# Semaphore waits around the expert loop: the SiLU buffer's reuse guard, and the zero-filled first scatter

A Trainium2 kernel in raw Bass, reviewed for correctness before it was run.

## The reference

~~~python
import jax, jax.numpy as jnp
from jax import lax
import numpy as np
D_MODEL = 1024
BATCH = 1
SEQ = 256
DEPTH = 2
N_A_LAYERS = DEPTH // 2
RET_HEADS = D_MODEL // 256
RET_DK = 256
RET_DV = 512
RET_CHUNK = 128
ATT_HEADS = D_MODEL // 128
ATT_HD = 128
MOBA_BLOCK = 256
MOBA_TOPK = 3
MOBA_QCHUNK = 16
D_FF = 2816
N_EXPERTS = 8
MOE_TOP_K = 2
D_FF_EXPERT = 3584
ALPHA = (2 * DEPTH) ** 0.25
BETA = (8 * DEPTH) ** -0.25
LN_EPS = 1e-5
GN_EPS = 1e-6
NEG_INF = -1e30
kernel_name = 'hybrid_retnet_moba_yoco_moe'
def layer_norm(x, g, b):
    xf = x.astype(jnp.float32)
    mu = jnp.mean(xf, -1, keepdims=True)
    var = jnp.mean(jnp.square(xf - mu), -1, keepdims=True)
    return ((xf - mu) * lax.rsqrt(var + LN_EPS) * g + b).astype(x.dtype)
def swiglu(x, w_in, w_out):
    gate, up = jnp.split(x @ w_in, 2, axis=-1)
    return (jax.nn.silu(gate) * up) @ w_out
def moe_swiglu(x, router, w_in, w_out):
    B, T, D = x.shape
    xt = x.reshape(B * T, D)
    logits = (xt @ router).astype(jnp.float32)
    top_v, top_i = lax.top_k(logits, MOE_TOP_K)
    top_w = jax.nn.softmax(top_v, axis=-1)
    gates = jnp.sum(jax.nn.one_hot(top_i, N_EXPERTS, dtype=jnp.float32) * top_w[..., None], axis=1)
    out = jnp.zeros_like(xt)
    for e in range(N_EXPERTS):
        out = out + gates[:, e:e + 1].astype(x.dtype) * swiglu(xt, w_in[e], w_out[e])
    return out.reshape(B, T, D)
def retention(x, w_in, gn_g, gn_b, w_out):
    B, T, _ = x.shape
    H, DK, DV, C = RET_HEADS, RET_DK, RET_DV, RET_CHUNK
    n = T // C
    q, k, v, g = jnp.split(x @ w_in, [H * DK, 2 * H * DK, 2 * H * DK + H * DV], axis=-1)
    def to_chunks(t, d):
        return t.astype(jnp.float32).reshape(B, n, C, H, d).transpose(1, 0, 3, 2, 4)
    qc = to_chunks(q, DK)
    kc = to_chunks(k * DK ** -0.5, DK)
    vc = to_chunks(v, DV)
    lg = jnp.log1p(-jnp.exp2(-5.0 - jnp.arange(H, dtype=jnp.float32)))
    i = jnp.arange(C)
    rel = i[:, None] - i[None, :]
    inner_decay = jnp.where(rel >= 0, jnp.exp(jnp.maximum(rel, 0) * lg[:, None, None]), 0.0)
    q_decay = jnp.exp((i + 1) * lg[:, None])[..., None]
    k_decay = jnp.exp((C - 1 - i) * lg[:, None])[..., None]
    chunk_decay = jnp.exp(C * lg)[:, None, None]
    def step(state, inp):
        qi, ki, vi = inp
        att = jnp.einsum('bhid,bhjd->bhij', qi, ki) * inner_decay
        y = (jnp.einsum('bhij,bhjv->bhiv', att, vi)
             + jnp.einsum('bhid,bhdv->bhiv', qi * q_decay, state))
        state = state * chunk_decay + jnp.einsum('bhjd,bhjv->bhdv', ki * k_decay, vi)
        return state, y
    s0 = jnp.zeros((B, H, DK, DV), jnp.float32)
    _, ys = lax.scan(step, s0, (qc, kc, vc))
    y = ys.transpose(1, 0, 3, 2, 4).reshape(B, T, H, DV)
    mu = jnp.mean(y, -1, keepdims=True)
    var = jnp.mean(jnp.square(y - mu), -1, keepdims=True)
    yn = ((y - mu) * lax.rsqrt(var + GN_EPS)).reshape(B, T, H * DV) * gn_g + gn_b
    return (jax.nn.silu(g) * yn.astype(x.dtype)) @ w_out
def shared_kv(h, kv_w):
    B, T, _ = h.shape
    k, v = jnp.split(h @ kv_w, 2, axis=-1)
    nb = -(-T // MOBA_BLOCK)
    pad = nb * MOBA_BLOCK - T
    def to_heads(t):
        t = t.reshape(B, T, ATT_HEADS, ATT_HD).transpose(0, 2, 1, 3)
        return jnp.pad(t, ((0, 0), (0, 0), (0, pad), (0, 0)))
    kp, vp = to_heads(k), to_heads(v)
    k_mean = kp.reshape(B, ATT_HEADS, nb, MOBA_BLOCK, ATT_HD).mean(axis=3)
    return kp, vp, k_mean
def moba_attention(x, w_q, w_out, kp, vp, k_mean):
    B, T, _ = x.shape
    H, HD, BL = ATT_HEADS, ATT_HD, MOBA_BLOCK
    nb = k_mean.shape[2]
    ks = min(MOBA_TOPK, nb)
    scale = HD ** -0.5
    slopes = jnp.exp2(-8.0 / H * (jnp.arange(H, dtype=jnp.float32) + 1.0))
    q = (x @ w_q).reshape(B, T, H, HD).transpose(0, 2, 1, 3)
    gate = jnp.einsum('bhtd,bhnd->bhtn', q, k_mean).astype(jnp.float32)
    qblk = jnp.arange(T) // BL
    past = jnp.arange(nb)[None, :] < qblk[:, None]
    _, sel = lax.top_k(jnp.where(past, gate, NEG_INF), ks)
    kb = kp.reshape(B, H, nb, BL, HD)
    vb = vp.reshape(B, H, nb, BL, HD)
    gather = jax.vmap(jax.vmap(lambda blocks, ix: blocks[ix]))
    offs = jnp.arange(BL)
    def attend(c):
        t0 = c * MOBA_QCHUNK
        blk = t0 // BL
        tq = t0 + jnp.arange(MOBA_QCHUNK)
        qc = lax.dynamic_slice_in_dim(q, t0, MOBA_QCHUNK, axis=2)
        ic = lax.dynamic_slice_in_dim(sel, t0, MOBA_QCHUNK, axis=2)
        kg, vg = gather(kb, ic), gather(vb, ic)
        sg = jnp.einsum('bhqd,bhqnkd->bhqnk', qc, kg).astype(jnp.float32) * scale
        kpos = ic[..., None] * BL + offs
        dist_g = (tq[None, None, :, None, None] - kpos).astype(jnp.float32)
        sg = sg - slopes[None, :, None, None, None] * dist_g
        sg = jnp.where((ic < blk)[..., None], sg, NEG_INF)
        ko = lax.dynamic_slice_in_dim(kp, blk * BL, BL, axis=2)
        vo = lax.dynamic_slice_in_dim(vp, blk * BL, BL, axis=2)
        so = jnp.einsum('bhqd,bhkd->bhqk', qc, ko).astype(jnp.float32) * scale
        opos = blk * BL + offs
        dist_o = (tq[:, None] - opos[None, :]).astype(jnp.float32)
        so = so - slopes[None, :, None, None] * dist_o[None, None]
        so = jnp.where((opos[None, :] <= tq[:, None])[None, None], so, NEG_INF)
        s_all = jnp.concatenate([sg.reshape(B, H, MOBA_QCHUNK, ks * BL), so], axis=-1)
        p = jax.nn.softmax(s_all, axis=-1).astype(vp.dtype)
        pg = p[..., :ks * BL].reshape(B, H, MOBA_QCHUNK, ks, BL)
        po = p[..., ks * BL:]
        return (jnp.einsum('bhqnk,bhqnkd->bhqd', pg, vg)
                + jnp.einsum('bhqk,bhkd->bhqd', po, vo))
    outs = lax.map(attend, jnp.arange(T // MOBA_QCHUNK))
    o = outs.transpose(1, 0, 3, 2, 4).reshape(B, T, H * HD)
    return o @ w_out
def setup_inputs(seed: int = 0) -> dict:
    key = jax.random.key(seed)
    ks = jax.random.split(key, 16)
    D = D_MODEL
    n_a = N_A_LAYERS
    n_b = DEPTH - n_a
    n_dense = (DEPTH + 1) // 2
    n_moe = DEPTH // 2
    qk_w = RET_HEADS * RET_DK
    v_w = RET_HEADS * RET_DV
    def nrm(k, shape, scale):
        return jax.random.normal(k, shape, jnp.float32) * scale
    x = nrm(ks[0], (BATCH, SEQ, D), 1.0)
    ln_g = 1.0 + nrm(ks[1], (DEPTH, 2, D), 0.02)
    ln_b = nrm(ks[2], (DEPTH, 2, D), 0.02)
    col_scale = jnp.concatenate([jnp.ones((2 * qk_w,), jnp.float32),
                                 jnp.full((v_w,), BETA, jnp.float32),
                                 jnp.ones((v_w,), jnp.float32)])
    ret_w_in = nrm(ks[3], (n_a, D, 2 * qk_w + 2 * v_w), D ** -0.5) * col_scale
    ret_gn_g = 1.0 + nrm(ks[4], (n_a, v_w), 0.02)
    ret_gn_b = nrm(ks[5], (n_a, v_w), 0.02)
    ret_w_out = nrm(ks[6], (n_a, v_w, D), BETA * v_w ** -0.5)
    kv_scale = jnp.concatenate([jnp.ones((D,), jnp.float32), jnp.full((D,), BETA, jnp.float32)])
    kv_w = nrm(ks[7], (D, 2 * ATT_HEADS * ATT_HD), D ** -0.5) * kv_scale
    moba_w_q = nrm(ks[8], (n_b, D, ATT_HEADS * ATT_HD), D ** -0.5)
    moba_w_out = nrm(ks[9], (n_b, ATT_HEADS * ATT_HD, D), BETA * D ** -0.5)
    ffn_w_in = nrm(ks[10], (n_dense, D, 2 * D_FF), D ** -0.5)
    ffn_w_out = nrm(ks[11], (n_dense, D_FF, D), BETA * D_FF ** -0.5)
    moe_router = nrm(ks[12], (n_moe, D, N_EXPERTS), D ** -0.5)
    moe_w_in = nrm(ks[13], (n_moe, N_EXPERTS, D, 2 * D_FF_EXPERT), D ** -0.5)
    moe_w_out = nrm(ks[14], (n_moe, N_EXPERTS, D_FF_EXPERT, D), BETA * D_FF_EXPERT ** -0.5)
    return {'x': x, 'ln_g': ln_g, 'ln_b': ln_b,
            'ret_w_in': ret_w_in, 'ret_gn_g': ret_gn_g, 'ret_gn_b': ret_gn_b, 'ret_w_out': ret_w_out,
            'kv_w': kv_w, 'moba_w_q': moba_w_q, 'moba_w_out': moba_w_out,
            'ffn_w_in': ffn_w_in, 'ffn_w_out': ffn_w_out,
            'moe_router': moe_router, 'moe_w_in': moe_w_in, 'moe_w_out': moe_w_out}
def reference(x, ln_g, ln_b, ret_w_in, ret_gn_g, ret_gn_b, ret_w_out, kv_w, moba_w_q, moba_w_out,
              ffn_w_in, ffn_w_out, moe_router, moe_w_in, moe_w_out):
    h = x
    kp = vp = k_mean = None
    for layer in range(DEPTH):
        if layer < N_A_LAYERS:
            mix = retention(h, ret_w_in[layer], ret_gn_g[layer], ret_gn_b[layer], ret_w_out[layer])
        else:
            j = layer - N_A_LAYERS
            mix = moba_attention(h, moba_w_q[j], moba_w_out[j], kp, vp, k_mean)
        h = layer_norm(ALPHA * h + mix, ln_g[layer, 0], ln_b[layer, 0])
        if layer % 2 == 0:
            f = swiglu(h, ffn_w_in[layer // 2], ffn_w_out[layer // 2])
        else:
            f = moe_swiglu(h, moe_router[layer // 2], moe_w_in[layer // 2], moe_w_out[layer // 2])
        h = layer_norm(ALPHA * h + f, ln_g[layer, 1], ln_b[layer, 1])
        if layer == N_A_LAYERS - 1:
            kp, vp, k_mean = shared_kv(h, kv_w)
    return h
_drawn_inputs = setup_inputs
def setup_inputs(seed=0):
    import zlib
    import numpy as np
    out = dict(_drawn_inputs(seed))
    spreads = {}
    factors = {'ret_gn_g': 7.605, 'ret_gn_b': 8.0}
    for name, (base, spread) in spreads.items():
        noise = np.random.default_rng([zlib.crc32(name.encode()), seed]).standard_normal(out[name].shape)
        drawn = base * np.exp(spread * noise) if base else spread * noise
        out[name] = __import__('jax').numpy.asarray(drawn.astype(out[name].dtype))
    for name, factor in factors.items():
        out[name] = (out[name] * factor).astype(out[name].dtype)
    return out
~~~

## The kernel before

This version passed the check below.

Parts that the change does not touch are left out, as marked.

~~~python
import math
from contextlib import ExitStack
import concourse.bass as bass
import concourse.mybir as mybir
ALU = mybir.AluOpType
ACT = mybir.ActivationFunctionType
AX = mybir.AxisListType
F32 = mybir.dt.float32
F32R = mybir.dt.float32r
U32 = mybir.dt.uint32
I32 = mybir.dt.int32
P = 128
BANK = 512
RAW = 6
SPLIT = 3
AHEAD = 3
UNIT = 2048
LN_EPS, GN_EPS = 1e-5, 1e-6
NEVER = 3e38
def build(nc, x, ln_g, ln_b, ret_w_in, ret_gn_g, ret_gn_b, ret_w_out, kv_w, moba_w_q, moba_w_out,
          ffn_w_in, ffn_w_out, moe_router, moe_w_in, moe_w_out, out):
    _, SEQ, D = x.shape
    T = SEQ // P
    KD = D // P
    DEPTH = ln_g.shape[0]
    ALPHA = (2 * DEPTH) ** 0.25
    RH = D // 256
    VW = ret_w_out.shape[1]
    DV = VW // RH
    RIN = ret_w_in.shape[2]
    AH = D // P
    FF = ffn_w_out.shape[1]
    FB = 256
    NFB = FF // FB
    EX = moe_router.shape[2]
    EFF = moe_w_out.shape[2]
    NEB = EFF // BANK
    assert T == 2 and KD == 8 and DV == BANK and NFB % 2 == 1 and EX == 8
    U_RET_IN = 0
    U_RET_OUT = U_RET_IN + RIN // BANK * 2
    U_FFN = U_RET_OUT + VW // P // 2
    U_KVQ = U_FFN + 3 * NFB
    U_ATT_OUT = U_KVQ + 3 * D // BANK * 2
    U_MOE = U_ATT_OUT + KD // 2
    JOB_UNITS = 6 * NEB
    assert JOB_UNITS % RAW == 0 and RAW % SPLIT == 0
    DR_XT = [0, 20, 24, 38]
    DR_PROJ = [4, 28]
    DR_QK = [16, 34]
# ... lines 50 to 61 left out
    XT_BANKS = [6, 7, 0, 1]
    PROJ_BANKS = [(2, 3), (4, 5), (0, 1)]
    FILLED_XT = [0, 12, 16, 28]
    FILLED_QK = [4, 20]
    LAST_SUM = [U_FFN - 1, U_KVQ - 1, U_MOE - 1]
    ctx = ExitStack()
    with ctx:
        def sem(name):
            return ctx.enter_context(nc.semaphore(name))
# ... lines 71 to 138 left out
        y_hi, _ = place("y_hi", [P, D], F32R)
        y_lo, _ = place("y_lo", [P, D], F32R)
        sel, _ = place("sel", [P, T, P], F32R)
        selT, _ = place("selT", [P, T * P], F32R)
        logits, _ = place("logits", [P, T, EX])
        top, _ = place("top", [P, T, 8])
# ... lines 145 to 154 left out
        ps = ctx.enter_context(nc.psum_tensor("ps", [P, 8, BANK], F32))
# ... lines 156 to 215 left out
        e_silu = sem("e_silu")
        e_mul = sem("e_mul")
        gT_done = sem("gT_done")
        gT_hi_done = sem("gT_hi_done")
        gT_lo_done = sem("gT_lo_done")
        y_hi_done = sem("y_hi_done")
        y_lo_done = sem("y_lo_done")
        selT_done = sem("selT_done")
        selT_ready = sem("selT_ready")
        scattered = sem("scattered")
        summed = sem("summed")
        dve_step = sem("dve_step")
        def number(u, r):
            return u + RAW * r
# ... lines 230 to 371 left out
        def _(act):
# ... lines 373 to 399 left out
            nc.scalar.activation(router_hi[:, :, :], router[:, :, :], ACT.Copy).then_inc(router_split, 1)
            drain_proj(U_RET_IN, RIN // BANK // 3, rows_flat)
            for g in range(0, 8, 2):
                act.wait_ge(filled, FILLED_QK[0] + g + 1)
                nc.scalar.activation(qkT[:, 4 * (g // 2):4 * (g // 2) + 4, 0:P], bank(XT_BANKS[g % 4], 4),
                                     ACT.Copy).then_inc(act_drained, 1)
            act.wait_ge(dve_drained, DR_QK[0])
            act.wait_ge(act_drained, DR_QK[0])
            for t in range(T):
                nc.scalar.activation(gated[:, :, t, :], gated[:, :, t, :], ACT.Silu).then_inc(silu_g, 1)
            for head in range(RH + 1):
                if head < RH:
                    act.wait_ge(gn_var, T * (head + 1))
                    nc.scalar.activation(gstd[:, :], gmv[:, :, 1], ACT.Sqrt, bias=eps[:, 1:2]).then_inc(gn_std, 1)
                if head >= 1:
                    for t in range(T):
                        act.wait_ge(zT_done, T * (head - 1) + t + 1)
                        nc.scalar.activation(zT_hi[:, 4 * (head - 1):4 * head, t * P:(t + 1) * P],
                                             bank(6 + t, 4), ACT.Copy).then_inc(zT_hi_done, 1)
            for u in range(U_RET_OUT, U_FFN):
                split_hi(act, u + AHEAD)
            norm_std(0)
            drain_xT(1)
            def silu_block(*u_up):
                unit_done(act, *u_up)
                nc.scalar.activation(act2[:, :, :], ps[:, 0:2, 0:FB], ACT.Silu).then_inc(f_silu, 1)
            def drain_fT(b):
                act.wait_ge(fT_done, b + 1)
                nc.scalar.activation(fT_hi[:, :, :], bank(6, 2), ACT.Copy).then_inc(fT_hi_done, 1)
            split_hi(act, U_FFN + AHEAD)
            silu_block(U_FFN + 1, 0)
            split_hi(act, U_FFN + 1 + AHEAD)
            with act.Fori(0, NFB // 2) as r:
                for half in range(2):
                    u = U_FFN + 2 + 3 * half + AHEAD
                    split_hi(act, u, r)
                    drain_fT(2 * r + half)
                    split_hi(act, u + 1, r)
                    silu_block(U_FFN + 3 + 3 * half, r)
                    split_hi(act, u + 2, r)
            drain_fT(NFB - 1)
            split_hi(act, U_KVQ - 1 + AHEAD)
            norm_std(1)
            drain_xT(2)
            drain_proj(U_KVQ, 2, kvq_flat)
            for g in range(0, 8, 2):
                act.wait_ge(filled, FILLED_QK[1] + g + 1)
                nc.scalar.activation(kqT[:, 4 * (g // 2):4 * (g // 2) + 4, 0:P], bank(XT_BANKS[g % 4], 4),
                                     ACT.Copy, scale=1.0 if g < 4 else P ** -0.5).then_inc(act_drained, 1)
            for t in range(T):
                for head in range(AH):
                    if head == 0:
                        act.wait_ge(max_ready, t + 1)
                    w = P * (t + 1)
                    nc.scalar.activation(prob[:, t, head, 0:w], prob[:, t, head, 0:w], ACT.Exp,
                                         bias=neg_max[:, t, head:head + 1],
                                         accum_out=psum_p[:, t, head:head + 1]).then_inc(p_exp, 1)
            for head in range(AH):
                if head % 2 == 0:
                    act.wait_ge(pT_done, head + 1)
                    nc.scalar.activation(pT[:, 0, :], ps[:, XT_BANKS[head % 4], 0:3 * P], ACT.Copy).then_inc(pT_act, 1)
                elif head >= 3:
                    act.wait_ge(o_done, (head - 1) // 2)
                    nc.scalar.activation(xT_hi[:, head - 3:head - 1, :], bank(2 + (head - 3) // 2, 2),
                                         ACT.Copy).then_inc(oT_hi_done, 1)
            act.wait_ge(o_done, AH // 2)
            nc.scalar.activation(xT_hi[:, AH - 2:AH, :], bank(1 + AH // 2, 2), ACT.Copy).then_inc(oT_hi_done, 1)
            for u in range(U_ATT_OUT, U_MOE):
                split_hi(act, u + AHEAD)
            norm_std(2)
            drain_xT(3)
            act.wait_ge(h_ready, T * 3)
            nc.scalar.activation(h_hi[:, :, :], h[:, :, :], ACT.Copy).then_inc(h_hi_done, 1)
            act.wait_ge(gap_ready, 1)
            nc.scalar.activation(two[:, 1, :], two[:, 0, :], ACT.Exp).then_inc(gap_exp, 1)
            def drain_xg(j):
                act.wait_ge(gathered, j + 1)
                nc.scalar.activation(xg_hi[:, :, :].rearrange("p k n -> p (k n)"),
                                     ps[:, 4:6, :].rearrange("p b n -> p (b n)"), ACT.Copy).then_inc(xg_hi_done, 1)
            def silu_e(n, u_gate, r):
                unit_done(act, u_gate, r)
                act.wait_ge(e_mul, n)
                nc.scalar.activation(act4[:, :], ps[:, 0, :], ACT.Silu).then_inc(e_silu, 1)
            def drain_gT(n):
                act.wait_ge(gT_done, n + 1)
                nc.scalar.activation(gT_hi[:, :, :], bank(6, 4), ACT.Copy).then_inc(gT_hi_done, 1)
            def job(j):
                split_hi(act, U_MOE + 3, NEB * j)
                silu_e(NEB * j, U_MOE + 1, NEB * j)
                split_hi(act, U_MOE + 4, NEB * j)
                split_hi(act, U_MOE + 5, NEB * j)
                split_hi(act, U_MOE + 6, NEB * j)
                act.wait_ge(selT_done, j + 1)
                nc.scalar.activation(selT[:, :], ps[:, 7, 0:T * P], ACT.Copy).then_inc(selT_ready, 1)
                with act.Fori(1, NEB) as b:
                    n = NEB * j + b
                    u = U_MOE - 2 + AHEAD
                    split_hi(act, u, n)
                    silu_e(n, U_MOE - 1, n)
                    drain_gT(n - 1)
                    for k in range(1, 6):
                        split_hi(act, u + k, n)
                drain_gT(NEB * j + NEB - 1)
                drain_xg(j + 1)
                split_hi(act, U_MOE + JOB_UNITS - 2 + AHEAD, NEB * j)
                unit_done(act, U_MOE + JOB_UNITS - 1, NEB * j)
                nc.scalar.activation(y_hi[:, :], ps[:, 2:4, :].rearrange("p b n -> p (b n)"), ACT.Copy).then_inc(y_hi_done, 1)
                split_hi(act, U_MOE + JOB_UNITS - 1 + AHEAD, NEB * j)
            drain_xg(0)
            with act.Fori(0, EX) as j:
                job(j)
            act.wait_ge(over_ready, 1)
            more = act.value_load(over[0:1, 0:1], min_val=0, max_val=1)
            with act.If(more > 0):
                with act.Fori(EX, 2 * EX) as j:
                    job(j)
            norm_std(3)
        @block.vector
        def _(dve):
            step = [0]
            def then(ins):
                step[0] += 1
                ins.then_inc(dve_step, 1)
                dve.wait_ge(dve_step, step[0])
            def lo_of(dst, src, hi):
                return nc.vector.tensor_tensor(dst, src, hi.bitcast(F32), ALU.subtract)
            def drain_xT(n):
                for g in range(4):
                    t, c = g // 2, 4 * (g % 2)
                    dve.wait_ge(act_drained, DR_XT[n] + g + 1)
                    lo_of(xT_lo[:, c:c + 4, t * P:(t + 1) * P], bank(XT_BANKS[g], 4),
                          xT_hi[:, c:c + 4, t * P:(t + 1) * P]).then_inc(dve_drained, 1)
            def drain_proj(u0, iters, dst):
                with dve.Fori(0, iters) as r:
                    for m in range(3):
                        split_lo(dve, u0 + 2 * m + AHEAD, r)
                        unit_done(dve, u0 + 2 * m + 1, r)
                        nc.vector.tensor_copy(dst[:, bass.ds((3 * r + m) * T * BANK + BANK, BANK)],
                                              ps[:, PROJ_BANKS[m][1], :]).then_inc(dve_drained, 1)
                        split_lo(dve, u0 + 2 * m + 1 + AHEAD, r)
            def norm(n):
                if n < 3:
                    unit_done(dve, LAST_SUM[n], 0)
                    for t in range(T):
                        nc.vector.scalar_tensor_tensor(out=h[:, t, :], in0=h[:, t, :], scalar=ALPHA,
                                                       in1=ps[:, 2 + 2 * t:4 + 2 * t, :].rearrange("p b n -> p (b n)"),
                                                       op0=ALU.mult, op1=ALU.add)\
                            .then_inc(dve_step, 1)
                        step[0] += 1
                    dve.wait_ge(dve_step, step[0])
                for t in range(T):
                    for k in range(2):
                        ins = nc.vector.bn_stats(stats[:, t, k, :], h[:, t, k * BANK:(k + 1) * BANK])
                    then(ins)
                    nc.vector.bn_aggr(mean_var[:, t, :], stats[:, t, :, :].rearrange("p k s -> p (k s)")).then_inc(ln_var, 1)
                dve.wait_ge(ln_landed[n], 32)
                for t in range(T):
                    dve.wait_ge(ln_std, T * n + t + 1)
                    then(nc.vector.reciprocal(rstd[:, t:t + 1], std[:, t:t + 1]))
                    then(nc.vector.scalar_tensor_tensor(out=h[:, t, :], in0=h[:, t, :], scalar=mean_var[:, t, 0:1],
                                                        in1=ln_gb[:, 0, :], op0=ALU.subtract, op1=ALU.mult))
                    nc.vector.scalar_tensor_tensor(out=h[:, t, :], in0=h[:, t, :], scalar=rstd[:, t:t + 1],
                                                   in1=ln_gb[:, 1, :], op0=ALU.mult, op1=ALU.add).then_inc(h_ready, 1)
            drain_xT(0)
            for u in range(AHEAD):
                split_lo(dve, u)
            drain_proj(U_RET_IN, RIN // BANK // 3, rows_flat)
            for g in range(1, 8, 2):
                dve.wait_ge(filled, FILLED_QK[0] + g + 1)
                nc.vector.tensor_copy(qkT[:, 4 * (g // 2):4 * (g // 2) + 4, P:2 * P],
                                      bank(XT_BANKS[g % 4], 4)).then_inc(dve_drained, 1)
            def decayed(head):
                dve.wait_ge(score_done, head + 1)
                if head == 0:
                    dve.wait_ge(decay_ready, 1)
                if head >= 2:
                    dve.wait_ge(ret_y, T * (head - 1))
                for a, b, c in ((0, SEQ, 0), (SEQ, SEQ + P, 0)):
# ... lines 578 to 604 left out
                    for t in range(T):
                        dve.wait_ge(zT_hi_done, T * (head - 1) + t + 1)
                        lo_of(zT_lo[:, 4 * (head - 1):4 * head, t * P:(t + 1) * P], bank(6 + t, 4),
                              zT_hi[:, 4 * (head - 1):4 * head, t * P:(t + 1) * P]).then_inc(zT_lo_done, 1)
            for u in range(U_RET_OUT, U_FFN):
                split_lo(dve, u + AHEAD)
            norm(0)
            drain_xT(1)
            def mul_block(b):
                dve.wait_ge(f_silu, b + 1)
                nc.vector.tensor_tensor(hid2[:, :, :], act2[:, :, :], ps[:, 0:2, FB:2 * FB], ALU.mult).then_inc(f_mul, 1)
            def drain_fT(b):
                dve.wait_ge(fT_hi_done, b + 1)
                lo_of(fT_lo[:, :, :], bank(6, 2), fT_hi[:, :, :]).then_inc(fT_lo_done, 1)
            split_lo(dve, U_FFN + AHEAD)
            mul_block(0)
            split_lo(dve, U_FFN + 1 + AHEAD)
            with dve.Fori(0, NFB // 2) as r:
                for half in range(2):
                    u = U_FFN + 2 + 3 * half + AHEAD
                    split_lo(dve, u, r)
                    drain_fT(2 * r + half)
                    split_lo(dve, u + 1, r)
                    mul_block(2 * r + half + 1)
                    split_lo(dve, u + 2, r)
            drain_fT(NFB - 1)
            split_lo(dve, U_KVQ - 1 + AHEAD)
            norm(1)
            drain_xT(2)
            drain_proj(U_KVQ, 2, kvq_flat)
            for g in range(1, 8, 2):
                dve.wait_ge(filled, FILLED_QK[1] + g + 1)
                nc.vector.tensor_scalar(kqT[:, 4 * (g // 2):4 * (g // 2) + 4, P:2 * P], bank(XT_BANKS[g % 4], 4),
                                        1.0 if g < 4 else P ** -0.5, None, ALU.mult).then_inc(dve_drained, 1)
            dve.wait_ge(tables, 5)
            for t in range(T):
                w = P * (t + 1)
                dve.wait_ge(s_done, t + 1)
                for head in range(AH):
                    s = ps[:, 2 + head // 4, (head % 4) * P:(head % 4 + 1) * P] if t == 0 else \
                        ps[:, 4 + head // 2, (head % 2) * SEQ:(head % 2 + 1) * SEQ]
                    ins = nc.vector.scalar_tensor_tensor(out=prob[:, t, head, 0:w], in0=past[:, t, 0:w],
                                                         scalar=-2.0 ** (-8.0 / AH * (head + 1)), in1=s,
                                                         op0=ALU.mult, op1=ALU.add)
                then(ins)
                nc.vector.tensor_reduce(neg_max[:, t, :], prob[:, t, :, 0:w], AX.X, ALU.max,
                                        negate=True).then_inc(max_ready, 1)
            for t in range(T):
                w = P * (t + 1)
                dve.wait_ge(p_exp, AH * (t + 1))
                then(nc.vector.reciprocal(inv_p[:, t, :], psum_p[:, t, :]))
                for head in range(AH):
                    nc.vector.tensor_scalar(prob[:, t, head, 0:w], prob[:, t, head, 0:w],
                                            inv_p[:, t, head:head + 1], None, ALU.mult).then_inc(p_ready, 1)
            for head in range(AH):
                if head % 2 == 1:
                    dve.wait_ge(pT_done, head + 1)
                    nc.vector.tensor_copy(pT[:, 1, :], ps[:, XT_BANKS[head % 4], 0:3 * P]).then_inc(pT_dve, 1)
                elif head >= 4:
                    dve.wait_ge(oT_hi_done, head // 2 - 1)
                    lo_of(xT_lo[:, head - 4:head - 2, :], bank(2 + (head - 4) // 2, 2),
                          xT_hi[:, head - 4:head - 2, :]).then_inc(oT_lo_done, 1)
            for pair in (AH // 2 - 2, AH // 2 - 1):
                dve.wait_ge(oT_hi_done, pair + 1)
                lo_of(xT_lo[:, 2 * pair:2 * pair + 2, :], bank(2 + pair, 2),
                      xT_hi[:, 2 * pair:2 * pair + 2, :]).then_inc(oT_lo_done, 1)
            for u in range(U_ATT_OUT, U_MOE):
                split_lo(dve, u + AHEAD)
            norm(2)
            dve.wait_ge(router_split, 1)
            nc.vector.tensor_tensor(router_lo[:, :, :], router[:, :, :], router_hi[:, :, :].bitcast(F32),
                                    ALU.subtract).then_inc(router_split, 1)
            drain_xT(3)
            dve.wait_ge(h_hi_done, 1)
            nc.vector.tensor_tensor(h_lo[:, :, :], h[:, :, :], h_hi[:, :, :].bitcast(F32),
                                    ALU.subtract).then_inc(h_split, 1)
            nc.vector.tensor_scalar(h[:, :, :], h[:, :, :], ALPHA, None, ALU.mult).then_inc(dve_step, 1)
            step[0] += 1
            nc.vector.memset(y_hi[:, :].bitcast(F32), 0.0).then_inc(dve_step, 1)
            nc.vector.memset(y_lo[:, :].bitcast(F32), 0.0).then_inc(dve_step, 1)
            nc.vector.memset(selT[:, :].bitcast(F32), 0.0).then_inc(dve_step, 1)
            nc.vector.memset(gate_of[:, :, 0:1], 0.0).then_inc(dve_step, 1)
            nc.vector.memset(slot_of[:, :, 2 * EX:2 * EX + 1], -1.0).then_inc(dve_step, 1)
            step[0] += 5
            dve.wait_ge(logit_done, 1)
            then(nc.vector.tensor_copy(logits[:, :, :], ps[:, 2, 0:T * EX].rearrange("p (t e) -> p t e", t=T)))
            for t in range(T):
                then(nc.vector.max(top[:, t, :], logits[:, t, :]))
                then(nc.vector.max_index(top_i[:, t, :], top[:, t, :], logits[:, t, :]))
            nc.vector.tensor_tensor(two[:, 0, :], top[:, :, 1], top[:, :, 0], ALU.subtract).then_inc(gap_ready, 1)
            then(nc.vector.tensor_copy(top_f[:, :, :], top_i[:, :, 0:2]))
            for k in range(2):
                for t in range(T):
                    then(nc.vector.tensor_scalar(hot[:, k, t, :], iota_slot[:, 0:EX], top_f[:, t, k:k + 1], None,
                                                 ALU.is_equal))
            nc.vector.tensor_tensor(member[:, :, :], hot[:, 0, :, :], hot[:, 1, :, :], ALU.add).then_inc(member_ready, 1)
            dve.wait_ge(gap_exp, 1)
            then(nc.vector.tensor_scalar(two[:, 2, :], two[:, 1, :], 1.0, None, ALU.add))
            then(nc.vector.reciprocal(two[:, 2, :], two[:, 2, :]))
            then(nc.vector.tensor_tensor(two[:, 3, :], two[:, 1, :], two[:, 2, :], ALU.mult))
            for t in range(T):
                then(nc.vector.tensor_scalar(hot_w[:, t, :], hot[:, 1, t, :], two[:, 3, t:t + 1], None, ALU.mult))
                for k in range(2):
                    then(nc.vector.scalar_tensor_tensor(out=gate_of[:, t, 1 + k * EX:1 + (k + 1) * EX],
                                                        in0=hot[:, 0, t, :], scalar=two[:, 2, t:t + 1],
                                                        in1=hot_w[:, t, :], op0=ALU.mult, op1=ALU.add))
            dve.wait_ge(rank_done, 1)
            for t in range(T):
                then(nc.vector.scalar_tensor_tensor(out=slot_of[:, t, 0:EX], in0=ps[:, 6, t * EX:(t + 1) * EX],
                                                    scalar=1.0, in1=member[:, t, :], op0=ALU.add, op1=ALU.mult))
            then(nc.vector.tensor_scalar(slot_of[:, :, 0:EX], slot_of[:, :, 0:EX], -1.0, None, ALU.add))
            then(nc.vector.tensor_scalar(slot_of[:, :, EX:2 * EX], slot_of[:, :, 0:EX], -float(P), None, ALU.add))
            then(nc.vector.tensor_reduce(most[:, :], ps[:, 6, T * EX:(T + 1) * EX], AX.X, ALU.max))
            nc.vector.tensor_scalar(over[:, :], most[:, :], float(P), None, ALU.is_gt).then_inc(over_ready, 1)
            def select(j):
                for t in range(T):
                    ins = nc.vector.tensor_scalar(sel[:, t, :], iota_slot[:, :], slot_of[:, t, bass.ds(j, 1)], None,
                                                  ALU.is_equal)
                ins.then_inc(sel_ready, 1)
            def drain_xg(j):
                dve.wait_ge(gathered, j + 1)
                nc.vector.tensor_copy(xg_lo[:, :, :].rearrange("p k n -> p (k n)"),
                                      ps[:, 0:2, :].rearrange("p b n -> p (b n)")).then_inc(xg_lo_done, 1)
            def mul_e(n, u_up, r):
                unit_done(dve, u_up, r)
                dve.wait_ge(e_silu, n + 1)
                nc.vector.tensor_tensor(hid4[:, :], act4[:, :], ps[:, 1, :], ALU.mult).then_inc(e_mul, 1)
            def drain_gT(n):
                dve.wait_ge(gT_hi_done, n + 1)
                lo_of(gT_lo[:, :, :], bank(6, 4), gT_hi[:, :, :]).then_inc(gT_lo_done, 1)
            def add_scattered(j, t):
                dve.wait_ge(scattered, T * j + t + 1)
                nc.vector.scalar_tensor_tensor(out=h[:, t, :], in0=ps[:, 4:6, :].rearrange("p b n -> p (b n)"),
                                               scalar=gate_of[:, t, bass.ds(j, 1)], in1=h[:, t, :],
                                               op0=ALU.mult, op1=ALU.add).then_inc(summed, 1)
            def job(j):
                split_lo(dve, U_MOE + 3, NEB * j)
                add_scattered(j, 0)
                split_lo(dve, U_MOE + 4, NEB * j)
                split_lo(dve, U_MOE + 5, NEB * j)
                mul_e(NEB * j, U_MOE + 3, NEB * j)
                split_lo(dve, U_MOE + 6, NEB * j)
                add_scattered(j, 1)
                dve.wait_ge(selT_done, j + 1)
                select(j + 1)
                with dve.Fori(1, NEB) as b:
                    n = NEB * j + b
                    u = U_MOE - 2 + AHEAD
                    split_lo(dve, u, n)
                    split_lo(dve, u + 1, n)
                    drain_gT(n - 1)
                    split_lo(dve, u + 2, n)
                    mul_e(n, U_MOE + 1, n)
                    for k in range(3, 6):
                        split_lo(dve, u + k, n)
                drain_gT(NEB * j + NEB - 1)
                drain_xg(j + 1)
                split_lo(dve, U_MOE + JOB_UNITS - 2 + AHEAD, NEB * j)
                dve.wait_ge(y_hi_done, j + 1)
                lo_of(y_lo[:, :], ps[:, 2:4, :].rearrange("p b n -> p (b n)"), y_hi[:, :]).then_inc(y_lo_done, 1)
                split_lo(dve, U_MOE + JOB_UNITS - 1 + AHEAD, NEB * j)
            select(0)
            drain_xg(0)
# ... lines 768 to 771 left out
            with dve.If(more > 0):
                with dve.Fori(EX, 2 * EX) as j:
                    job(j)
            jobs = EX + EX * more
            for t in range(T):
                add_scattered(jobs, t)
                dve.wait_ge(summed, T * jobs + t + 1)
            norm(3)
        @block.tensor
        def _(pe):
# ... lines 782 to 944 left out
                v = slice((head % 4) * P, (head % 4 + 1) * P)
                pe.matmul(o, kvq[:, 2 + head // 4, 0, v], pT[:, head % 2, 0:SEQ], start=True, stop=False,
                          skip_group_check=True)
                last = pe.matmul(o[:, P:SEQ], kvq[:, 2 + head // 4, 1, v], pT[:, head % 2, SEQ:SEQ + P],
                                 start=False, stop=True, skip_group_check=True)
                if head % 2 == 1:
                    last.then_inc(o_done, 1)
            pe.wait_ge(oT_lo_done, AH // 2)
            for i in range(KD // 2):
                out_product(U_ATT_OUT + i, 0, xT_hi[:, 2 * i:2 * i + 2], xT_lo[:, 2 * i:2 * i + 2],
                            i == 0, i == KD // 2 - 1)
            transposes_x(3)
            pe.wait_ge(router_split, 2)
            for t in range(T):
                tok = slice(t * P, (t + 1) * P)
                for k in range(KD):
                    last = passes(ps[:, 2, t * EX:(t + 1) * EX], xT_hi[:, k, tok], xT_lo[:, k, tok],
                                  router_hi[:, k, :], router_lo[:, k, :], k == 0, k == KD - 1)
            last.then_inc(logit_done, 1)
            pe.wait_ge(member_ready, 1)
            pe.wait_ge(tables, 5)
            pe.matmul(ps[:, 6, 0:EX], before[:, :], member[:, 0, :], start=True, stop=True)
            for c, second in enumerate((before, ones)):
                at = slice((c + 1) * EX, (c + 2) * EX)
                pe.matmul(ps[:, 6, at], ones[:, :], member[:, 0, :], start=True, stop=False)
                last = pe.matmul(ps[:, 6, at], second[:, :], member[:, 1, :], start=False, stop=True)
            last.then_inc(rank_done, 1)
            def gather(j):
                pe.wait_ge(sel_ready, j + 1)
                for b0, src in ((4, h_hi), (0, h_lo)):
                    for k in range(KD):
                        for t in range(T):
                            last = pe.matmul(ps[:, b0 + k // 4, (k % 4) * P:(k % 4 + 1) * P],
                                             src[:, t, k * P:(k + 1) * P], sel[:, t, :],
                                             start=(t == 0), stop=(t == T - 1))
                last.then_inc(gathered, 1)
            def scatter(j, t):
                for half in range(2):
                    n = slice(half * BANK, (half + 1) * BANK)
                    pe.matmul(ps[:, 4 + half, :], selT[:, t * P:(t + 1) * P], y_hi[:, n], start=True, stop=False)
                    last = pe.matmul(ps[:, 4 + half, :], selT[:, t * P:(t + 1) * P], y_lo[:, n],
                                     start=False, stop=True)
                last.then_inc(scattered, 1)
            def moe_in_product(u, r, part):
                for q in range(2):
                    unit_ready(u + q, r)
                    for c in range(4):
                        k = 4 * q + c
                        w = slice(c * BANK, (c + 1) * BANK)
                        last = passes(ps[:, part, :], xg_hi[:, k, :], xg_lo[:, k, :],
                                      whi[:, (u + q) % SPLIT, w], wlo[:, (u + q) % SPLIT, w], k == 0, k == KD - 1)
                    last.then_inc(unit_used, 1)
            def moe_out_product(u, r, first, last_k):
                for q in range(2):
                    unit_ready(u + q, r)
                    for c in range(2):
                        for half in range(2):
                            w = slice((2 * c + half) * BANK, (2 * c + half + 1) * BANK)
                            last = passes(ps[:, 2 + half, :], gT_hi[:, 2 * q + c, :], gT_lo[:, 2 * q + c, :],
                                          whi[:, (u + q) % SPLIT, w], wlo[:, (u + q) % SPLIT, w],
                                          first and q == 0 and c == 0, last_k and q == 1 and c == 1)
                    last.then_inc(unit_used, 1)
            def transposes_g(n):
                pe.wait_ge(e_mul, n + 1)
                for k in range(4):
                    last = pe.transpose(ps[:, 6, k * P:(k + 1) * P], hid4[:, k * P:(k + 1) * P], ident[:, :])
                last.then_inc(gT_done, 1)
            def moe_block(j, b, first):
                n = NEB * j + b
                pe.wait_ge(e_silu, n)
                moe_in_product(U_MOE - 2, n, 0)
                transposes_g(n - 1)
                moe_in_product(U_MOE, n, 1)
                pe.wait_ge(gT_lo_done, n)
                moe_out_product(U_MOE + 2, n, first, False)
            def job(j):
                pe.wait_ge(xg_hi_done, j + 1)
                pe.wait_ge(xg_lo_done, j + 1)
                moe_in_product(U_MOE, NEB * j, 0)
                pe.wait_ge(y_lo_done, j)
                pe.wait_ge(selT_ready, j)
                scatter(j, 0)
                moe_in_product(U_MOE + 2, NEB * j, 1)
                pe.wait_ge(summed, T * j + 1)
                scatter(j, 1)
                for t in range(T):
                    last = pe.transpose(ps[:, 7, t * P:(t + 1) * P], sel[:, t, :].bitcast(F32), ident[:, :])
                last.then_inc(selT_done, 1)
                moe_block(j, 1, True)
                with pe.Fori(2, NEB) as b:
                    moe_block(j, b, False)
                transposes_g(NEB * j + NEB - 1)
                pe.wait_ge(summed, T * j + T)
                gather(j + 1)
                pe.wait_ge(gT_lo_done, NEB * j + NEB)
                moe_out_product(U_MOE + JOB_UNITS - 2, NEB * j, False, True)
            pe.wait_ge(h_split, 1)
            gather(0)
            with pe.Fori(0, EX) as j:
                job(j)
            pe.wait_ge(over_ready, 1)
            more = pe.value_load(over[0:1, 0:1], min_val=0, max_val=1)
            with pe.If(more > 0):
                with pe.Fori(EX, 2 * EX) as j:
                    job(j)
            jobs = EX + EX * more
            pe.wait_ge(xg_hi_done, jobs + 1)
            pe.wait_ge(y_lo_done, jobs)
            pe.wait_ge(selT_ready, jobs)
            scatter(jobs, 0)
            pe.wait_ge(summed, T * jobs + 1)
            scatter(jobs, 1)
_INS = ['x', 'ln_g', 'ln_b', 'ret_w_in', 'ret_gn_g', 'ret_gn_b', 'ret_w_out', 'kv_w', 'moba_w_q', 'moba_w_out',
        'ffn_w_in', 'ffn_w_out', 'moe_router', 'moe_w_in', 'moe_w_out']
def kernel(**inputs):
    import numpy as np
    import concourse.bacc as bacc
    from concourse.bass_utils import run_bass_kernel_spmd
    nc = bacc.Bacc("TRN2", target_bir_lowering=False, num_devices=1)
    arrays, args = {}, []
    for name in _INS:
        a = np.ascontiguousarray(inputs[name])
        arrays[f"in_{name}"] = a
        args.append(nc.dram_tensor(f"in_{name}", a.shape, mybir.dt.from_np(a.dtype), kind="ExternalInput").ap())
    args.append(nc.dram_tensor("out_h", inputs["x"].shape, F32, kind="ExternalOutput").ap())
    build(nc, *args)
    r = run_bass_kernel_spmd(nc, [arrays], core_ids=[0])
    return r.results[0]["out_h"]
~~~

## The change

The change trims and sharpens synchronisation in the mixture-of-experts jobs. The ScalarEngine waits on `e_mul` only for blocks 1 onward of a job, since block 0 follows the previous job's last `drain_gT`. The zero fills of `y_lo` and `selT` now signal `y_lo_done` and `selT_ready` themselves. The TensorEngine's scatter therefore waits for `j + 1` and names its producers directly, job 0 included.

~~~diff
--- before.py
+++ after.py
@@ -475,18 +475,17 @@
             def drain_xg(j):
                 act.wait_ge(gathered, j + 1)
                 nc.scalar.activation(xg_hi[:, :, :].rearrange("p k n -> p (k n)"),
                                      ps[:, 4:6, :].rearrange("p b n -> p (b n)"), ACT.Copy).then_inc(xg_hi_done, 1)
-            def silu_e(n, u_gate, r):
+            def silu_e(u_gate, r):
                 unit_done(act, u_gate, r)
-                act.wait_ge(e_mul, n)
                 nc.scalar.activation(act4[:, :], ps[:, 0, :], ACT.Silu).then_inc(e_silu, 1)
             def drain_gT(n):
                 act.wait_ge(gT_done, n + 1)
                 nc.scalar.activation(gT_hi[:, :, :], bank(6, 4), ACT.Copy).then_inc(gT_hi_done, 1)
             def job(j):
                 split_hi(act, U_MOE + 3, NEB * j)
-                silu_e(NEB * j, U_MOE + 1, NEB * j)
+                silu_e(U_MOE + 1, NEB * j)
                 split_hi(act, U_MOE + 4, NEB * j)
                 split_hi(act, U_MOE + 5, NEB * j)
                 split_hi(act, U_MOE + 6, NEB * j)
                 act.wait_ge(selT_done, j + 1)
@@ -494,9 +493,10 @@
                 with act.Fori(1, NEB) as b:
                     n = NEB * j + b
                     u = U_MOE - 2 + AHEAD
                     split_hi(act, u, n)
-                    silu_e(n, U_MOE - 1, n)
+                    act.wait_ge(e_mul, n)
+                    silu_e(U_MOE - 1, n)
                     drain_gT(n - 1)
                     for k in range(1, 6):
                         split_hi(act, u + k, n)
                 drain_gT(NEB * j + NEB - 1)
@@ -680,13 +680,13 @@
                                     ALU.subtract).then_inc(h_split, 1)
             nc.vector.tensor_scalar(h[:, :, :], h[:, :, :], ALPHA, None, ALU.mult).then_inc(dve_step, 1)
             step[0] += 1
             nc.vector.memset(y_hi[:, :].bitcast(F32), 0.0).then_inc(dve_step, 1)
-            nc.vector.memset(y_lo[:, :].bitcast(F32), 0.0).then_inc(dve_step, 1)
-            nc.vector.memset(selT[:, :].bitcast(F32), 0.0).then_inc(dve_step, 1)
+            nc.vector.memset(y_lo[:, :].bitcast(F32), 0.0).then_inc(y_lo_done, 1)
+            nc.vector.memset(selT[:, :].bitcast(F32), 0.0).then_inc(selT_ready, 1)
             nc.vector.memset(gate_of[:, :, 0:1], 0.0).then_inc(dve_step, 1)
             nc.vector.memset(slot_of[:, :, 2 * EX:2 * EX + 1], -1.0).then_inc(dve_step, 1)
-            step[0] += 5
+            step[0] += 3
             dve.wait_ge(logit_done, 1)
             then(nc.vector.tensor_copy(logits[:, :, :], ps[:, 2, 0:T * EX].rearrange("p (t e) -> p t e", t=T)))
             for t in range(T):
                 then(nc.vector.max(top[:, t, :], logits[:, t, :]))
@@ -1020,10 +1020,10 @@
             def job(j):
                 pe.wait_ge(xg_hi_done, j + 1)
                 pe.wait_ge(xg_lo_done, j + 1)
                 moe_in_product(U_MOE, NEB * j, 0)
-                pe.wait_ge(y_lo_done, j)
-                pe.wait_ge(selT_ready, j)
+                pe.wait_ge(y_lo_done, j + 1)
+                pe.wait_ge(selT_ready, j + 1)
                 scatter(j, 0)
                 moe_in_product(U_MOE + 2, NEB * j, 1)
                 pe.wait_ge(summed, T * j + 1)
                 scatter(j, 1)
@@ -1048,10 +1048,10 @@
                 with pe.Fori(EX, 2 * EX) as j:
                     job(j)
             jobs = EX + EX * more
             pe.wait_ge(xg_hi_done, jobs + 1)
-            pe.wait_ge(y_lo_done, jobs)
-            pe.wait_ge(selT_ready, jobs)
+            pe.wait_ge(y_lo_done, jobs + 1)
+            pe.wait_ge(selT_ready, jobs + 1)
             scatter(jobs, 0)
             pe.wait_ge(summed, T * jobs + 1)
             scatter(jobs, 1)
 _INS = ['x', 'ln_g', 'ln_b', 'ret_w_in', 'ret_gn_g', 'ret_gn_b', 'ret_w_out', 'kv_w', 'moba_w_q', 'moba_w_out',
~~~

## The check

The check is the build for the chip, then a run in the instruction-level simulator with its race detector on. The run must end, and the outputs must be finite and agree with the reference within bounds. The ways it can end:

A. it passes
B. a data race: two accesses to the same memory (SBUF, PSUM or DRAM) that nothing orders, a PSUM bank conflict among them
C. a semaphore race: a wait that different increments can meet, or an increment or clear that is not ordered with a wait and can change what the wait sees
D. deadlock or hang: instructions wait on each other for ever, whether the build finds the cycle, the simulator stops, or the run times out
E. NaN or inf turns up in an output or on the way
F. wrong values: finite, but they differ from the reference by more than the check allows
G. a read of memory that was never written or still holds another tile's data, or an access out of bounds
H. the build refuses the kernel: no space, an operand or instruction that the hardware rules do not allow, or a check of the builder such as low-precision accumulation
I. the chip stops the program with an error

## The review, before the run

**Removed `e_mul` wait, block 0 (riskiest).**
- `act4` is written by ACT in `silu_e` and read by DVE in `mul_e`. In job j, block 0 overwrites what `mul_e(NEB*j - 1)` read.
- Near the end of job j-1 ACT ran `drain_gT(NEB*j - 1)`, which waits `gT_done >= NEB*j`.
- PE makes that increment in `transposes_g(NEB*j - 1)`, after `pe.wait_ge(e_mul, n + 1)`, which is `e_mul >= NEB*j`. So the removed condition already holds, through DVE to PE to ACT.
- `gT_done` gets exactly NEB increments per job: NEB-1 from `moe_block` and one at the end of the job. No earlier count can satisfy the wait.
- `hid4` already relies on the same kind of chain, through `gT_hi_done`.
- Job 0 previously waited for `e_mul >= 0`, which was empty. Job EX inside the `If` follows job EX-1 by the same chain.

**Inner blocks.** `act.wait_ge(e_mul, n)` now stands before `unit_done` instead of after it. Both block the same queue with nothing between them, so no new cycle arises. Both `silu_e` calls match the new two-argument signature.

**`dve_step` count.** Of the five memsets, `y_hi`, `gate_of` and `slot_of` still increment it, and `step[0] += 3` matches. Later `then` waits, including those in `norm(3)`, keep exact targets.

**`y_lo_done`.**
- All increments come from DVE: one from the memset, then one per job. Before job j's scatter the value is 1 + j, and PE waits for `j + 1`.
- The wait still includes job j-1's `lo_of`, so it still protects PSUM banks 2-3 before the first `moe_out_product`.
- After the last job it is `jobs + 1`, as waited.
- The memset and job 0's `lo_of` write the same bytes. They are ordered by PE's wait, then `unit_used`, then ACT's `y_hi_done`, then DVE's wait.

**`selT_ready` (least trusted, because two engines now increment it).**
- DVE increments once and ACT once per job. PE's wait for 1 in job 0 must be met by the memset alone.
- ACT's first increment waits `selT_done >= 1`. PE raises that only after `pe.wait_ge(selT_ready, j + 1)` and both scatters, so ACT cannot stand in for DVE.
- In job j, PE needs 1 + j: the memset plus ACT's jobs 0 to j-1. ACT's increment to j + 2 comes after that wait through `selT_done`.
- The same chain orders the memset before ACT's first write of `selT`.
- `router_split` already uses this pattern: ACT increments, DVE waits and increments, PE waits for 2.

**First scatter.** `y_hi` still rides on `dve_step`. A later `then` waits for it before `select(0)` raises `sel_ready`, which `gather(0)` waits for. `y_lo` and `selT` now have direct waits. DVE does not itself wait on `y_lo_done` or `selT_ready`, but it uses neither buffer before PE's dependent work.

**Deadlock.** The memsets come before `dve.wait_ge(logit_done, 1)` and need nothing from the expert loop. PE's wait for 1 is therefore always reachable. The tail waits of `jobs + 1` have the form already used for `xg_hi_done`.

**PSUM.** In a job's inner blocks, bank 0 is read by SiLU after `unit_done` and rewritten after `pe.wait_ge(e_silu, n)`. Banks 4-5 are guarded by `summed` and `xg_hi_done`. None of this changed.

**Shapes, dtypes and numerics.** No operand or arithmetic changed. The zeros still exist before the first scatter, and `gate_of[:, :, 0:1]` is still zero, so job 0 adds nothing.

**Residual risk.** An omitted line could wait on `y_lo_done` or `selT_ready` with the old count. The omitted stretch of the DVE tail is four lines, just enough for the main job loop and the load of `more`, and every visible wait was updated.

Chances: A 94%, B 2%, C 2%, D 1%, E 0%, F 0.5%, G 0.3%, H 0.2%, I 0%.

Forecast: A

## The result

The version passed the check.

## Which parts matter

Each of these was run through the same check:

- the change without its part at lines 684 to 688 (from `nc.vector.memset(y_lo[:, :].bitcast(F32), 0.0).then_inc(dve_step, 1)`) of the kernel before: deadlocked ("DeadlockException: Deadlock detected! / simulate(): machine quiescent with 6 timeline(s) still parked — deadlock: /   core 0 I-1308: parked on SemWait { wait: SyncWait { sync_type: semaphore, id: 108, ant_name: Some("unit_used"), wait_mode: sem_ge_reg, wait_value: None, wait_reg: Some("Activation_tmp_1305") }, receive_overhead_ns: 8 }")
- the change without its part at lines 1024 to 1025 (from `pe.wait_ge(y_lo_done, j)`) of the kernel before: failed with a data race ("RaceCondition: Single-core race (core 0) / READ(y_hi_100) without proper synchronization with prior op WRITE(y_hi_100) which is Activation instruction #258, but this READ is only synchronized with Activation instructions through #257. / Prior Instruction I-1388 : ACT Activation wait:S[unit_used]>=R[Activation_tmp_1385] out=[dt.float32r@y_hi_100_set:[[1024, 128], [1, 1024]]] in=[dt.float32@ps_set+1024:[[4096, 128], [1, 1024]], 0, 1, 0] func=ActivationFunctionType.Copy  update:S[y_hi_done]++1")
- the change without its part at lines 1052 to 1053 (from `pe.wait_ge(y_lo_done, jobs)`) of the kernel before: failed with a data race ("RaceCondition: Single-core race (core 0) / READ(y_hi_100) without proper synchronization with prior op WRITE(y_hi_100) which is Activation instruction #671, but this READ is only synchronized with Activation instructions through #669. / Prior Instruction I-1388 : ACT Activation wait:S[unit_used]>=R[Activation_tmp_1385] out=[dt.float32r@y_hi_100_set:[[1024, 128], [1, 1024]]] in=[dt.float32@ps_set+1024:[[4096, 128], [1, 1024]], 0, 1, 0] func=ActivationFunctionType.Copy  update:S[y_hi_done]++1")

## Why

**Why every PE count rose by one.** The memsets of `y_lo` and `selT` now increment `y_lo_done` and `selT_ready`. Before the scatter of job j, each semaphore therefore ends at j + 1: one from the memset and one from each of jobs 0 to j-1. `pe.wait_ge(y_lo_done, j + 1)` and `pe.wait_ge(selT_ready, j + 1)` match this, and so do the tail waits for `jobs + 1`. The left-out runs show that these parts must change together.

**Raised waits without the raised producers.** This run deadlocked. In code order, PE's job 0 runs the first `moe_in_product`, then waits for `y_lo_done` to reach 1, and only after that comes `scatter(j, 0)` and the rest of the job. DVE's only remaining increment of `y_lo_done` is on its `lo_of` near the end of the job, after `dve.wait_ge(y_hi_done, j + 1)`. ACT raises `y_hi_done` only after `unit_done` on the job's last unit, which PE uses later than its parked wait. So PE waits for DVE, and DVE cannot reach that `lo_of`: it needs ACT, which needs PE, and even earlier DVE's `add_scattered(j, 0)` waits on `scattered`, which PE raises after its parked wait. The message shows one of six parked timelines, ACT on `unit_used`. `split_hi(act, U_MOE + 5, NEB * j)` is a likely place: with `SPLIT = 3` it reuses the slot of unit `U_MOE + 2`, which PE consumes after the wait. The helper is not printed, so this is an inference.

**Old counts in the loop.** The memset's increment then stands in for one job, so each wait can be met a job early. The run raced on `y_hi`. PE has no visible wait on `y_hi_done`; before `scatter(j, 0)` the visible code orders it after ACT's write only through `y_lo_done`, because DVE's `lo_of` waits for `y_hi_done` first. ACT instruction #258 wrote, and PE was ordered only through #257. The old counts in the tail failed the same way, at #671 against #669.

**Which jobs these were.** Taking each `split_hi` as one instruction, an ACT job has 6 before the inner loop, 6 trips of 8 (NEB is 3584/512 = 7), and 5 after it: 59. The two numbers differ by 413, which is 7 × 59, for the same I-1388. They are thus jobs 0 and 7 of the main loop. The last write before the tail was job 7's, so the overflow jobs under `If` did not execute in that run.

**The removed `e_mul` wait.** Block 0's `silu_e` overwrites `act4`, last read by `mul_e(NEB*j - 1)`. ACT's preceding `drain_gT(NEB*j - 1)` waits on `gT_done`, which PE raises after `pe.wait_ge(e_mul, n + 1)`. That is already `e_mul >= NEB*j`. In the inner loop `drain_gT(n - 1)` comes after `silu_e`, so that chain is missing. For a job's block 1 no other printed wait replaces it: DVE issues `split_lo` of that block's gate units, `U_MOE + 4` and `U_MOE + 5`, before `mul_e(NEB * j, ...)`, so `unit_done` on the gate does not imply the multiply, and the kept `act.wait_ge(e_mul, n)` is needed. In later blocks DVE issues those splits after `mul_e(n - 1, ...)`, which may order the multiply through PE as well. Dropping the wait would let block 1's SiLU overwrite `act4` under DVE's read; not run.

**`dve_step`.** Three of the five memsets still increment it, and `step[0] += 3` agrees. Keeping 5 would make the next `then` wait for a count never reached; not run.

**Not settled.** The overflow branch rests on reading the same `job` code and the same counts. No run varied the `e_mul` part alone, or `y_lo_done` and `selT_ready` separately.

## On a chip

The Trainium skill's page "VectorE: DVE Perf Modes" names a trn2 bug in which high-rate completion increments from one engine can deadlock another. The code increments a semaphore on nearly every ACT and DVE instruction, and no run shown was on a chip, so that stays open.

## The review in hindsight

The forecast was right. The deciding step was the count "Before job j's scatter the value is 1 + j, and PE waits for `j + 1`", together with the check that ACT's first increment of `selT_ready` comes after PE's own wait, so it cannot replace the memset's. The left-out runs confirm that producers and waits must move together.

One gap did not change the result. The review says what `y_lo_done` protects, "PSUM banks 2-3 before the first `moe_out_product`", and discusses `y_hi` only for the first scatter. It does not say that in every later job the same wait is PE's only visible ordering, before `scatter(j, 0)`, against ACT's write of `y_hi`. Both race messages name that buffer. The line to cite was `dve.wait_ge(y_hi_done, j + 1)` just before DVE's `lo_of`.

## What to carry to other kernels

When an initial fill starts to increment a semaphore that a loop also increments, raise every wait that counts the loop's increments by the fill's increment, in the loop and in the tail, and check that no loop increment from another engine can meet a wait in the fill's place. Raised waits without the new increment deadlocked here, and the new increment with old waits raced. List every buffer a wait covers indirectly: here a wait named for `y_lo` also ordered `y_hi`, written by another engine.
